# A change to a kernel

A Trainium2 kernel in Tile for eight cores. Each change is traced through the code before it is run; then its result is given, and at the end why.

## The inputs

From the reference program:

~~~python
D_MODEL = 1024
BATCH = 1
SEQ = 4096
DEPTH = 1
MEM_LEN = 256
EPS = 1e-6
LRU_WIDTH = D_MODEL
LRU_HEADS = 8
LRU_HEAD_DIM = LRU_WIDTH // LRU_HEADS
CONV_WIDTH = 4
LRU_C = 8.0
GLA_HEADS = 4
GLA_DV = D_MODEL // 8
GLA_DK = GLA_DV // 2
GLA_V_WIDTH = GLA_HEADS * GLA_DV
GLA_K_WIDTH = GLA_HEADS * GLA_DK
GLA_RANK = 16
GLA_TAU = 16.0
GLA_CHUNK = 64
XA_HEADS = 4
XA_HEAD_DIM = D_MODEL // 8
XA_WIDTH = XA_HEADS * XA_HEAD_DIM
MIX_WIDTH = LRU_WIDTH + GLA_V_WIDTH + XA_WIDTH
IN_SIZES = (LRU_WIDTH, GLA_K_WIDTH, GLA_K_WIDTH, GLA_V_WIDTH, GLA_RANK, XA_WIDTH, MIX_WIDTH)
IN_WIDTH = LRU_WIDTH + 2 * GLA_K_WIDTH + GLA_V_WIDTH + GLA_RANK + XA_WIDTH + MIX_WIDTH
kernel_name = "hybrid_rglru_gla_memxattn_parallel_heads"
_first_inputs = setup_float32
_narrow_inputs = setup_float32
~~~

The reference program's inputs, by name, type and shape, before any split over the cores:

~~~text
x: bfloat16 [1, 4096, 1024]
mem: bfloat16 [1, 256, 1024]
norm_g: bfloat16 [1, 1024]
mem_norm_g: bfloat16 [1, 1024]
w_in: bfloat16 [1, 1024, 4624]
conv_w: bfloat16 [1, 4, 1024]
conv_b: bfloat16 [1, 1024]
lru_w_a: bfloat16 [1, 8, 128, 128]
lru_b_a: bfloat16 [1, 8, 128]
lru_w_i: bfloat16 [1, 8, 128, 128]
lru_b_i: bfloat16 [1, 8, 128]
lru_lambda: bfloat16 [1, 1024]
gla_w_g2: bfloat16 [1, 16, 256]
gla_b_g: bfloat16 [1, 256]
gla_norm_g: bfloat16 [1, 512]
w_mem_kv: bfloat16 [1, 1024, 1024]
w_out: bfloat16 [1, 2048, 1024]
final_norm_g: bfloat16 [1024]
~~~

## The kernel

This version passes the check below. Lines that stand in the diff are not repeated here, as marked.

~~~python
import contextlib
import numpy as np
import concourse.bass as bass
from concourse import mybir
from concourse.libnrt import PhysicalAddress, get_dma_mask_from_physical, logical_to_physical_core_id
ACT = mybir.ActivationFunctionType
ALU = mybir.AluOpType
AX = mybir.AxisListType
F32 = mybir.dt.float32
F32R = mybir.dt.float32r
BF16 = mybir.dt.bfloat16
F16 = mybir.dt.float16
U8 = mybir.dt.uint8
ALL = ("core_a", "core_b", "hbm")
GROUPS = [list(range(8))]
T = 512
NB = 4
EPS = 1e-6
def input_shard_spec():
    return {"x": (None, ALL, None), "w_mem_kv": (None, None, ALL)}
def _tables():
    import ml_dtypes
    ident = np.eye(128, dtype=np.float32)
    j = np.arange(128)[:, None]
    i = np.arange(128)[None, :]
    cm = np.tile((j <= i).astype(np.uint8)[:, None, :], (1, 4, 1)).reshape(128, 512)
    sm = np.ones((128, 512), np.float32)
    sm[:, ::128] = 0.0
    rk = np.zeros((8, 128, 88), np.float32)
    for p in range(8):
        rk[p, :, p] = 1.0
        if p > 0:
            rk[p, :, 8 + p - 1] = 1.0
        rk[p, :, 16:24] = (np.arange(8) < p)
        for r in range(8):
            for r2 in range(8):
                rk[p, :, 24 + r * 8 + r2] = 1.0 if r < r2 < p else 0.0
    return ident.astype(ml_dtypes.bfloat16), ident.astype(np.float16), cm, sm, rk
def kernel(tc, ins, outs):
    nc = tc.nc
    es = contextlib.ExitStack()
    with es:
        E = mybir.EngineType
# ... lines 44 to 62 stand in the diff
    ps = es.enter_context(tc.psum_pool(name="ps", bufs=1))
    wpool = es.enter_context(tc.sbuf_pool(name="wp", bufs=5))
    wk = es.enter_context(tc.sbuf_pool(name="wk", bufs=2))
    lru_cm = tc.sbuf_pool(name="lru", bufs=1)
    lru = lru_cm.__enter__()
    early_cm = tc.sbuf_pool(name="early", bufs=1)
    early = early_cm.__enter__()
    def pt(shape, dt, tag, name):
        return ps.tile(shape, dt, tag=tag, bufs=4, name=name)
    xs = wpool.tile([128, NB, 1024], BF16, tag="w", name="xs")
    xv = ins["x"][0].rearrange("(b p) d -> p b d", p=128)
    for b in range(NB):
        nc.sync.dma_start(out=xs[:, b, :], in_=xv[:, b, :])
    eps_t = cst.tile([128, 1], F32, name="eps_t")
    nc.vector.memset(eps_t[:], EPS)
    warm = cst.tile([128, 1], F32, name="warm")
    nc.scalar.activation(warm[:], eps_t[:], ACT.Sqrt)
    identh = cst.tile([128, 128], F16, name="identh")
    nc.scalar.dma_start(out=identh[:], in_=identh_d[:])
    ngr = cst.tile([16, 128], BF16, name="ngr")
    nc.scalar.dma_start(out=ngr[0:8, :], in_=ins["norm_g"][:].rearrange("o (k p) -> (o k) p", p=128))
    nc.scalar.dma_start(out=ngr[8:16, :], in_=ins["mem_norm_g"][:].rearrange("o (k p) -> (o k) p", p=128))
    ident = cst.tile([128, 128], BF16, name="ident")
    nc.scalar.dma_start(out=ident[:], in_=ident_d[:])
    win = ins["w_in"][0].rearrange("(k p) n -> p k n", p=128)
    def load_w(c0, n, parts=1):
        t = wpool.tile([128, 8, n], BF16, tag="w", name=f"w{c0}")
        s = n // parts
        for i in range(parts):
            nc.sync.dma_start(out=t[:, :, i * s:(i + 1) * s], in_=win[:, :, c0 + i * s:c0 + (i + 1) * s])
        return t
    wu = [load_w(0, 512, 2)]
    memx = wpool.tile([128, 2, 1024], BF16, tag="w", name="memx")
    nc.sync.dma_start(out=memx[:], in_=ins["mem"][0].rearrange("(b p) d -> p b d", p=128))
    wkv = cst.tile([128, 8, 128], BF16, name="wkv")
    nc.sync.dma_start(out=wkv[:], in_=ins["w_mem_kv"][0].rearrange("(k p) n -> p k n", p=128))
    wu.append(load_w(512, 512))
    prow = cst.tile([128, 128], BF16, name="prow")
    nc.gpsimd.memset(prow[:], 0.0)
    PO = {}
    r0 = 0
    def prm(name, ap, n):
        nonlocal r0
        nc.gpsimd.dma_start(out=prow[r0:r0 + n, :], in_=ap)
        PO[name] = r0
        r0 += n
    prm("cb", ins["conv_b"][:].rearrange("o (k p) -> (o k) p", p=128), 8)
    prm("cw", ins["conv_w"][0].rearrange("w (k p) -> (w k) p", p=128), 32)
    prm("ba", ins["lru_b_a"][0], 8)
    prm("bi", ins["lru_b_i"][0], 8)
    prm("lam", ins["lru_lambda"][:].rearrange("o (k p) -> (o k) p", p=128), 8)
    prm("bg", ins["gla_b_g"][:].rearrange("o (k p) -> (o k) p", p=128), 2)
    prm("gn", ins["gla_norm_g"][:].rearrange("o (k p) -> (o k) p", p=128), 4)
    wa = cst.tile([128, 8, 128], BF16, name="wa")
    wi = cst.tile([128, 8, 128], BF16, name="wi")
    nc.gpsimd.dma_start(out=wa[:], in_=ins["lru_w_a"][0].rearrange("h i j -> i h j"))
    nc.gpsimd.dma_start(out=wi[:], in_=ins["lru_w_i"][0].rearrange("h i j -> i h j"))
    wg2 = cst.tile([16, 256], BF16, name="wg2")
    nc.gpsimd.dma_start(out=wg2[:], in_=ins["gla_w_g2"][0])
    wgl = cst.tile([128, 8, 16], BF16, name="wgl")
    nc.gpsimd.dma_start(out=wgl[:], in_=win[:, :, 2048:2064])
    sm = cst.tile([128, 512], F32, name="sm")
    nc.gpsimd.dma_start(out=sm[:], in_=sm_d[:])
    pid = nc.gpsimd.partition_id()
    rk = cst.tile([128, 88], F32, name="rk")
    nc.gpsimd.dma_start(out=rk[:], in_=rk_d[bass.ds(pid, 1), :, :].rearrange("o p f -> (o p) f"))
    cm = cst.tile([128, 512], U8, name="cm")
    nc.sync.dma_start(out=cm[:], in_=cm_d[:])
    wqk = load_w(1024, 512)
    wv = load_w(1536, 512)
    wgx = load_w(2064, 512)
    fng = cst.tile([128, 1024], BF16, name="fng")
    nc.sync.dma_start(out=fng[:], in_=ins["final_norm_g"][:].partition_broadcast(128))
    ones = cst.tile([128, 1], BF16, name="ones")
    nc.vector.memset(ones[:], 1.0)
    mhalf = cst.tile([128, 16], F32, name="mhalf")
    nc.vector.memset(mhalf[:], -0.5)
    kdz = cst.tile([128, 4, T], BF16, name="kdz")
    nc.gpsimd.memset(kdz[:], 0.0)
    att = cst.tile([128, 4, T], BF16, name="att")
    nc.gpsimd.memset(att[:], 0.0)
    sz = cst.tile([128, 4, 2, 128], BF16, name="sz")
    gam = cst.tile([128, 16], F32, name="gam")
    def rstd_of(ss, n):
        rs = wk.tile([128, 1], F32, tag="rs", bufs=4, name="rs")
        nc.scalar.activation(rs[:], ss, ACT.Sqrt, bias=eps_t[:], scale=1.0 / n)
        rr = wk.tile([128, 1], F32, tag="rr", bufs=8, name="rr")
        nc.vector.reciprocal(rr[:], rs[:])
        return rr
    def sumsq(src):
        junk = early.tile([128, 1024], BF16, tag="junk", bufs=1, name="junk")
        ss = wk.tile([128, 1], F32, tag="ss", bufs=4, name="ss")
# ... lines 155 to 161 stand in the diff
        tp = pt([128, 8, 128], F16, "aux", "tp")
        for k in range(8):
            nc.tensor.transpose(tp[:, k, :], h[:, k * 128:(k + 1) * 128], identh[:])
        return tp
    def g_evac(tp, g0, dst):
        g = gam[:, g0:g0 + 8].unsqueeze(2).to_broadcast([128, 8, 128])
# ... lines 168 to 176 stand in the diff
        for k in range(8):
            nc.tensor.matmul(pu[m][:, sl], lhsT=wu[0][:, k, m * 128:(m + 1) * 128], rhs=hT[:, k, sl],
                             start=(k == 0), stop=(k == 7))
    srcs = [(xs[:, b, :], 0, hT[:, :, b * 128:(b + 1) * 128]) for b in range(NB)]
    srcs += [(memx[:, b, :], 8, mT[:, :, b * 128:(b + 1) * 128]) for b in range(2)]
    tps = {}
    for b in range(7):
        if b < 6:
            h = scaled(srcs[b][0], sumsq(srcs[b][0]))
            tps[b] = h_T(h)
        if b == 3:
            u_half(0, 0)
            u_half(1, 0)
# ... lines 190 to 195 stand in the diff
    nc.tensor.transpose(pp[:], prow[:], ident[:])
    par = cst.tile([128, 128], F32, name="par")
    nc.vector.tensor_copy(par[:], pp[:])
    hb = cst.tile([128, 16], F32, name="hb")
    nc.vector.tensor_scalar(hb[:], par[:, PO["ba"]:PO["ba"] + 16], 0.5, None, ALU.mult)
    nbg = cst.tile([128, 2], F32, name="nbg")
    nc.vector.tensor_scalar(nbg[:], par[:, PO["bg"]:PO["bg"] + 2], -1.0, None, ALU.mult)
# ... lines 203 to 212 stand in the diff
    def proj(w, off, n=128):
        p = pt([n, T], F32, "mm", "pmm")
        for k in range(8):
            nc.tensor.matmul(p[:], lhsT=w[:, k, off:off + n], rhs=hT[:, k, :], start=(k == 0), stop=(k == 7))
        return p
    uT = lru.tile([128, 8, 3 + T], BF16, name="uT")
    mlt = uT[:, :, 3:]
    uc = lru.tile([128, 8, T], BF16, tag="uc", name="uc")
    aa = lru.tile([128, 8, T], F32, name="aa")
    bx = lru.tile([128, 8, T], BF16, name="bx")
    sumr = cst.tile([128, 8], F32, name="sumr")
    hs = cst.tile([128, 24], BF16, name="hs")
    tcv = {}
    def uevac(m, p):
        nc.scalar.copy(uT[:, m, 3:], p[:])
        nc.gpsimd.tensor_copy(hs[:, 3 * m:3 * m + 3], uT[:, m, T:T + 3])
        w0 = PO["cw"] + m
        t = lru.tile([128, T], BF16, tag="tcv", bufs=3, name="tcv")
        nc.gpsimd.tensor_scalar(t[:, 3:], uT[:, m, 3:T], par[:, w0:w0 + 1], col("cb", m), ALU.mult, ALU.add)
        tcv[m] = t
    def conv(*ms):
        for kk in range(1, 4):
            for m in ms:
                w0 = PO["cw"] + m
                dst = uc[:, m, 3:] if kk == 3 else tcv[m][:, 3:]
                nc.vector.scalar_tensor_tensor(dst, uT[:, m, 3 + kk:kk + T], par[:, w0 + 8 * kk:w0 + 8 * kk + 1], tcv[m][:, 3:], ALU.mult, ALU.add)
    def gates(m):
        pr = pt([128, T], F32, "aux", "pr")
        nc.tensor.matmul(pr[:, 3:], lhsT=wa[:, m, :], rhs=uc[:, m, 3:], start=True, stop=True)
        pi = pt([128, T], F32, "aux", "pi")
        nc.tensor.matmul(pi[:, 3:], lhsT=wi[:, m, :], rhs=uc[:, m, 3:], start=True, stop=True)
        return pr, pi
# ... lines 245 to 262 stand in the diff
    kvs = cst.tile([128, 256], F32R, name="kvs")
    nc.scalar.copy(kvs[:], kvp[:])
    kva = cst.tile([128, 8, 256], F32R, name="kva")
    G = {}
    for m in range(4, 8):
        p = proj(wu[1], (m - 4) * 128)
        uevac(m, p)
        G[m - 4] = gates(m - 4)
        if m >= 5:
            tanhs(m - 5, G[m - 5])
        if m % 2:
            conv(m - 1, m)
    with tc.collective(replica_groups=GROUPS, shared_outs=[kva[:]], sems=1) as cc:
        inc = cc.remote_dma_broadcast_einops(kva[:], kvs[:], remote_sem=cc.sems[0], repeat="R p f -> S p R f")
        cc.wait_inc(cc.sems[0], inc, acquire=[kva[:]])
    hr = cst.tile([128, 8, 24], BF16, name="hr")
# ... lines 279 to 351 stand in the diff
    halo = wk.tile([128, 24], F32, tag="halo", bufs=1, name="halo")
    nc.vector.tensor_reduce(halo[:], hsel[:], AX.X, ALU.add)
    nc.vector.tensor_copy(uT[:, :, 0:3], halo[:].rearrange("p (m c) -> p m c", c=3))
    ct = wk.tile([128, 2, 8, 3], F32, tag="ct", bufs=1, name="ct")
    def wcol(name, k=0, n=8):
        return par[:, PO[name] + k:PO[name] + k + n].unsqueeze(2).to_broadcast([128, n, 3])
    for kk in range(4):
        nc.vector.tensor_tensor(ct[:, 1], uT[:, :, kk:kk + 3], wcol("cw", 8 * kk), ALU.mult)
        nc.vector.tensor_tensor(ct[:, 0] if kk < 3 else uc[:, :, 0:3], ct[:, 1], wcol("cb") if kk == 0 else ct[:, 0], ALU.add)
    ph = pt([128, 2, 8, 3], F32, "aux", "ph")
    for m in range(8):
        nc.tensor.matmul(ph[:, 0, m, :], lhsT=wa[:, m, :], rhs=uc[:, m, 0:3], start=True, stop=True)
# ... lines 364 to 371 stand in the diff
    sr3 = wk.tile([128, 8], F32, tag="sr3", bufs=1, name="sr3")
    nc.vector.tensor_reduce(sr3[:], ct[:, 0], AX.X, ALU.add)
    nc.vector.tensor_tensor(sumr[:], sumr[:], sr3[:], ALU.add)
    apre = wk.tile([128, 8], F32, tag="apre", bufs=1, name="apre")
    nc.vector.tensor_tensor(apre[:], sumr[:], cc1[:], ALU.mult)
    nc.vector.tensor_tensor(apre[:], apre[:], ccT[:], ALU.add)
    nc.scalar.activation(ae[:, :, 0], apre[:], ACT.Exp)
    nc.vector.scalar_tensor_tensor(ct[:, 0], ct[:, 0], 1.0, cc1[:].unsqueeze(2).to_broadcast([128, 8, 3]), ALU.add, ALU.mult)
    nc.scalar.activation(aa[:, :, 0:3], ct[:, 0], ACT.Exp)
    nc.scalar.activation(ct[:, 1], ct[:, 0], ACT.Exp, scale=2.0)
    nc.vector.tensor_scalar(mlt[:, :, 0:3], ct[:, 1], -0.25, 0.25, ALU.mult, ALU.add)
    nc.vector.scalar_tensor_tensor(bx[:, :, 0:3], bx[:, :, 0:3], 1.0, uc[:, :, 0:3], ALU.add, ALU.mult)
    early_cm.__exit__(None, None, None)
    qx = cst.tile([128, 4, T], F32R, name="qx")
    def qx_tile(h):
        p = proj(wgx, h * 128)
        nc.scalar.copy(qx[:, h, :], p[:])
    krT = cst.tile([128, 2, 4, 128], BF16, name="krT")
    for t in range(2):
        tp = pt([128, 4, 128], F32, "aux", "ktp")
        for c in range(4):
            for hh in range(2):
                nc.tensor.matmul(tp[:, c, :], lhsT=kdz[:, 2 * t + hh, c * 128:(c + 1) * 128], rhs=ident[:], start=(hh == 0), stop=(hh == 1))
        nc.scalar.copy(krT[:, t], tp[:])
    kv = cst.tile([128, 4, 2, 128], BF16, name="kv")
    qx_tile(0)
    for c in range(4):
        pk = pt([128, 2, 256], F32, "aux", "pk")
        for t in range(2):
            nc.tensor.matmul(pk[:, t, :], lhsT=krT[:, t, c, :], rhs=vs[:, c, t * 256:(t + 1) * 256], start=True, stop=True)
        for hh in range(2):
            sl = slice(64 * hh, 64 * hh + 64)
            nc.vector.tensor_tensor(kv[sl, c], pk[sl, :, hh * 128:(hh + 1) * 128],
                                    sdec[sl, 1, :, c:c + 1].to_broadcast([64, 2, 128]), ALU.mult)
    st = cst.tile([128, 2, 128], F32, name="st")
    for c in range(1, 4):
        for t in range(2):
            nc.vector.scalar_tensor_tensor(st[:, t, :], kv[:, 0, t, :] if c == 1 else st[:, t, :], sdec[:, 2, t, c:c + 1], kv[:, c, t, :], ALU.mult, ALU.add)
    gs = cst.tile([128, 130], F32, name="gs")
    nc.vector.tensor_copy(gs[:, 0:128].bitcast(BF16), st[:].rearrange("p t v -> p (t v)"))
    nc.vector.tensor_copy(gs[:, 128:130], ld[:])
    gr = cst.tile([128, 8, 130], F32, name="gr")
    with tc.collective(replica_groups=GROUPS, shared_outs=[gr[:]], sems=1) as cc:
# ... lines 415 to 426 stand in the diff
    wg = {i: load_w(2576 + 512 * i, 512) for i in (2, 0, 1, 3)}
    def gproj(m):
# ... lines 429 to 452 stand in the diff
    for t in range(2):
        nc.vector.tensor_tensor(wl[:, t], rk[:, 24:88].rearrange("p (r s) -> p r s", s=8),
# ... lines 455 to 461 stand in the diff
        for t in range(2):
            g = gr[:, r, t * 64:(t + 1) * 64].bitcast(BF16)
            if r == 0:
                nc.vector.tensor_scalar(s_in[:, t, :], g, wr[:, t, 0:1], None, ALU.mult)
            else:
# ... lines 467 to 478 stand in the diff
        for c in range(4):
            cs = slice(c * 128, c * 128 + 128)
            nc.tensor.matmul(po[:, cs], lhsT=sz[hl, c, h // 2, :], rhs=qd[hl, h // 2, cs], start=(c == 0), stop=False)
        for c in range(4):
            cs = slice(c * 128, c * 128 + 128)
# ... lines 484 to 550 stand in the diff
                nc.tensor.matmul(pscr[:, i, :], lhsT=qx[:, 2 * hp + i, b * 128:(b + 1) * 128], rhs=kva[:, 2 * hp + i, :], start=True, stop=True)
# ... lines 552 to 558 stand in the diff
            rsm = wk.tile([128, 2], F32, tag="rsm", bufs=4, name="rsm")
            nc.vector.reciprocal(rsm[:], sums[:])
            for i in range(2):
# ... lines 562 to 573 stand in the diff
        pxo = pt([128, 4, 128], F32, "aux", "pxo")
        for h in range(4):
            for mb in range(2):
                nc.tensor.matmul(pxo[:, h, :], lhsT=vmm[:, mb, h, :], rhs=pT[:, h, mb, :], start=(mb == 0), stop=(mb == 1))
        bs = slice(b * 128, b * 128 + 128)
        nc.vector.tensor_tensor(sg[:, 12:16, bs], pxo[:], sg[:, 12:16, bs], ALU.mult)
    def op_mm(p, b, n, k0, k1):
        bs = slice(b * 128, b * 128 + 128)
# ... lines 582 to 621 stand in the diff
~~~

## The check

Each version is built for the chip and then run in the instruction-level simulator with its race detector on. The run must end, and the outputs must be finite and agree with the reference within bounds. A version can fail by a data race, a semaphore race, a deadlock, NaN or inf, wrong values, a read of memory that it has not written, or a refusal by the build. The simulator fills memory that was never written with NaN and refuses most reads of bytes that still belong to an earlier tile. Tile gives a tile its slot at its first write; tiles of one tag take their slots in the order in which the code first writes them, while other ready work may be reordered; a deadlock over slots is found when the kernel is built. The race detector takes semaphore waits and drains, with what follows from them, as order. Queue order serves between TensorE's matmuls and transposes, except in the row-tile case below; on another engine it does not order a compute instruction's write after an earlier compute instruction's read, whatever the distance. It also counts as data races, when nothing orders them, two engines on one PSUM bank and 32-partition quadrant, reads included; two matmuls from different row tiles of one tiling mode into one bank and quadrant; and two Pool instructions in which different Q7 cores both read or both write the same 16 partitions, the cores being counted from each operand's start partition. A wait on an engine's compute instruction covers its earlier compute instructions. Most reads of SBUF or PSUM bytes last written under another tensor's name are refused, padding included.

## Change 1, to the kernel above

~~~diff
--- before.py
+++ after.py
@@ -44,19 +44,18 @@
         es.enter_context(tc.manual_schedule(engines={E.PE, E.Activation, E.DVE}))
         _body(tc, nc, es, ins, outs[0])
 def _to_rank0(tc, cc, rec, src):
-    total = 0
-    masks = {}
     for arm in tc.SwitchCoreId([mybir.EngineType.Pool], n=128):
         rank = arm.logical % 8
-        dst = logical_to_physical_core_id(arm.logical - rank, arm.node_id_4, trn_type="TRN2")
-        mask = get_dma_mask_from_physical(int(arm) % 128, dst)
-        pa = PhysicalAddress.from_phys(dst)
-        masks[int(arm)] = mask
-        cc.remote_dma(rec[:, rank, :], src[:], remote_sem=cc.sems[0], pid=pa.pnc, routing_id=pa.rid, dma_engine_mask=mask)
+        group = [logical_to_physical_core_id(arm.logical - rank + r, arm.node_id_4, trn_type="TRN2") for r in range(8)]
+        mask = get_dma_mask_from_physical(group[rank], group[0])
+        pa = PhysicalAddress.from_phys(group[0])
+        for n in range(2):
+            cc.remote_dma(rec[:, rank, n * 512:(n + 1) * 512], src[:, n], remote_sem=cc.sems[n],
+                          pid=pa.pnc, routing_id=pa.rid, dma_engine_mask=mask)
         if rank == 0:
-            group = [logical_to_physical_core_id(arm.logical + r, arm.node_id_4, trn_type="TRN2") for r in range(8)]
-            n = sum(bin(get_dma_mask_from_physical(g, dst)).count("1") for g in group)
-            cc.wait_inc(cc.sems[0], n, acquire=[rec[:]])
+            inc = sum(bin(get_dma_mask_from_physical(g, group[0])).count("1") for g in group)
+            for n in range(2):
+                cc.wait_inc(cc.sems[n], inc, acquire=[rec[:, :, n * 512:(n + 1) * 512]])
 def _body(tc, nc, es, ins, out):
     ident_d, identh_d, cm_d, sm_d, rk_d = [nc.inline_tensor(a, name=f"tab{i}") for i, a in enumerate(_tables())]
     cst = es.enter_context(tc.sbuf_pool(name="cst", bufs=1))
@@ -155,7 +154,7 @@
         nc.scalar.activation(junk[:], src, ACT.Square, accum_out=ss[:])
         return rstd_of(ss[:], 1024)
     def scaled(src, rr):
-        h = early.tile([128, 1024], F16, tag="h", bufs=3, name="h")
+        h = early.tile([128, 1024], F16, tag="h", bufs=2, name="h")
         nc.vector.tensor_scalar(h[:], src, rr[:], None, ALU.mult)
         return h
     def h_T(h):
@@ -168,9 +167,7 @@
         nc.vector.tensor_tensor(dst, tp[:], g, ALU.mult)
     hT = cst.tile([128, 8, T], F16, name="hT")
     mT = early.tile([128, 8, 256], F16, name="mT")
-    pn = pt([128, 16], BF16, "aux", "pn")
-    nc.tensor.transpose(pn[:], ngr[:], ident[0:16, 0:16])
-    nc.vector.tensor_copy(gam[:], pn[:])
+    glr = cst.tile([16, T], BF16, name="glr")
     pu = [pt([128, T], F32, "mm", "pu") for _ in range(4)]
     def u_half(m, half):
         sl = slice(256 * half, 256 * half + 256)
@@ -190,6 +187,15 @@
         if b == 4:
             u_half(2, 0)
             u_half(3, 0)
+        if b == 1:
+            pn = pt([128, 16], BF16, "aux", "pn")
+            nc.tensor.transpose(pn[:], ngr[:], ident[0:16, 0:16])
+            nc.vector.tensor_copy(gam[:], pn[:])
+        if b == 5:
+            pg = pt([16, T], F32, "aux", "pg")
+            for k in range(8):
+                nc.tensor.matmul(pg[:], lhsT=wgl[:, k, :], rhs=hT[:, k, :], start=(k == 0), stop=(k == 7))
+            nc.scalar.copy(glr[:], pg[:])
         if b > 0:
             g_evac(tps[b - 1], srcs[b - 1][1], srcs[b - 1][2])
     pp = pt([128, 128], BF16, "aux", "pp")
@@ -203,10 +209,8 @@
     splam = cst.tile([128, 8], F32, name="splam")
     nc.scalar.activation(splam[:], par[:, PO["lam"]:PO["lam"] + 8], ACT.Softplus, scale=-1.0)
     cc1 = cst.tile([128, 8], F32, name="cc1")
-    cc2 = cst.tile([128, 8], F32, name="cc2")
     ccT = cst.tile([128, 8], F32, name="ccT")
     nc.vector.tensor_scalar(cc1[:], splam[:], -4.0, None, ALU.mult)
-    nc.vector.tensor_scalar(cc2[:], splam[:], -8.0, None, ALU.mult)
     nc.vector.tensor_scalar(ccT[:], splam[:], -4.0 * T, None, ALU.mult)
     def col(name, k=0):
         return par[:, PO[name] + k:PO[name] + k + 1]
@@ -245,18 +249,26 @@
     def tanhs(m, g):
         nc.scalar.activation(aa[:, m, 3:], g[0][:, 3:], ACT.Tanh, bias=hb[:, m:m + 1], scale=0.5, accum_out=sumr[:, m:m + 1])
         nc.scalar.activation(bx[:, m, 3:], g[1][:, 3:], ACT.Tanh, bias=hb[:, 8 + m:9 + m], scale=0.5)
-        nc.gpsimd.tensor_scalar(bx[:, m, 3:], bx[:, m, 3:], 1.0, None, ALU.add)
-        nc.gpsimd.tensor_tensor(bx[:, m, 3:], bx[:, m, 3:], uc[:, m, 3:], ALU.mult)
+    def bx0(m):
+        nc.vector.scalar_tensor_tensor(bx[:, m, 3:], bx[:, m, 3:], 1.0, uc[:, m, 3:], ALU.add, ALU.mult)
     def exps(m):
         a2 = lru.tile([128, T], F32, tag="a2", bufs=2, name="a2")
-        nc.scalar.activation(a2[:, 3:], aa[:, m, 3:], ACT.Exp, bias=cc2[:, m:m + 1], scale=cc2[:, m:m + 1])
         nc.scalar.activation(aa[:, m, 3:], aa[:, m, 3:], ACT.Exp, bias=cc1[:, m:m + 1], scale=cc1[:, m:m + 1])
+        nc.gpsimd.tensor_tensor(a2[:, 3:], aa[:, m, 3:], aa[:, m, 3:], ALU.mult)
         nc.gpsimd.tensor_scalar(mlt[:, m, 3:], a2[:, 3:], -0.25, 0.25, ALU.mult, ALU.add)
+    spl = lru.tile([128, 2, T], F32, tag="spl", name="spl")
     for m in range(4):
         u_half(m, 1)
+        if m == 0:
+            for t in range(2):
+                pl = pt([128, T], F32, "aux", "pl")
+                nc.tensor.matmul(pl[:], lhsT=wg2[:, t * 128:(t + 1) * 128], rhs=glr[:], start=True, stop=True)
+                nc.scalar.activation(spl[:, t, :], pl[:], ACT.Softplus, bias=nbg[:, t:t + 1], scale=-1.0)
         uevac(m, pu[m])
         if m % 2:
             conv(m - 1, m)
+    cum = cst.tile([128, 2, T], F32, name="cum")
+    nc.vector.tensor_tensor_scan(cum[:, 0, :], sm[:], spl[:, 0, :], 0.0, ALU.mult, ALU.add)
     kvp = pt([128, 256], F32, "aux", "kvp")
     for k in range(8):
         nc.tensor.matmul(kvp[:], lhsT=wkv[:, k, :], rhs=mT[:, k, :], start=(k == 0), stop=(k == 7))
@@ -279,73 +291,58 @@
     with tc.collective(replica_groups=GROUPS, shared_outs=[hr[:]], sems=1) as cc:
         inc = cc.remote_dma_broadcast_einops(hr[:], hs[:], remote_sem=cc.sems[0], repeat="R p f -> S p R f")
         cc.wait_inc(cc.sems[0], inc, acquire=[hr[:]])
-    spl = lru.tile([128, 2, T], F32, tag="spl", name="spl")
+    nc.vector.tensor_tensor_scan(cum[:, 1, :], sm[:], spl[:, 1, :], 0.0, ALU.mult, ALU.add)
     qs = lru.tile([128, 2, T], BF16, tag="qs", name="qs")
     ks = lru.tile([128, 2, T], BF16, tag="ks", name="ks")
     vs = cst.tile([128, 4, 512], BF16, name="vs")
-    glr = cst.tile([16, T], BF16, name="glr")
-    pg = proj(wgl, 0, 16)
-    tanhs(3, G[3])
-    nc.scalar.copy(glr[:], pg[:])
-    G[4] = gates(4)
-    exps(0)
-    pq0 = proj(wqk, 0)
-    tanhs(4, G[4])
-    pls = []
-    for t in range(2):
-        pl = pt([128, T], F32, "aux", "pl")
-        nc.tensor.matmul(pl[:], lhsT=wg2[:, t * 128:(t + 1) * 128], rhs=glr[:], start=True, stop=True)
-        pls.append(pl)
-    for t in range(2):
-        nc.scalar.activation(spl[:, t, :], pls[t][:], ACT.Softplus, bias=nbg[:, t:t + 1], scale=-1.0)
-    nc.scalar.activation(qs[:, 0, :], pq0[:], ACT.Copy, scale=0.125)
-    for i in range(5, 8):
-        G[i] = gates(i)
-        p = proj(wqk, 128 * (i - 4))
-        tanhs(i, G[i])
-        if i == 5:
-            nc.scalar.activation(qs[:, 1, :], p[:], ACT.Copy, scale=0.125)
-        else:
-            nc.scalar.copy(ks[:, i - 6, :], p[:])
-        exps(i - 4)
-    cum = cst.tile([128, 2, T], F32, name="cum")
-    for t in range(2):
-        nc.vector.tensor_tensor_scan(cum[:, t, :], sm[:], spl[:, t, :], 0.0, ALU.mult, ALU.add)
     c4 = cum[:].rearrange("p t (c i) -> p t c i", i=128)
     dm = spl
     sdec = cst.tile([128, 3, 2, 4], F32, name="sdec")
     dml = wk.tile([128, 2, 4], F32, tag="dml", bufs=1, name="dml")
-    nc.vector.tensor_tensor(dml[:], c4[:, :, :, 63], c4[:, :, :, 127], ALU.subtract)
+    eq = lru.tile([128, 2, T], BF16, tag="eq", name="eq")
+    ek = lru.tile([128, 2, T], BF16, tag="ek", name="ek")
     ld = cst.tile([128, 2], F32, name="ld")
-    nc.vector.tensor_reduce(ld[:], c4[:, :, :, 127], AX.X, ALU.add)
-    for t in range(2):
-        nc.vector.tensor_tensor(dm[:, t, :].rearrange("p (c i) -> p c i", i=128), c4[:, t],
-                                c4[:, t, :, 63:64].to_broadcast([128, 4, 128]), ALU.subtract)
+    qd = cst.tile([128, 2, T], BF16, name="qd")
+    for i in range(4):
+        if i == 0:
+            tanhs(3, G[3])
+        p = proj(wqk, 128 * i)
+        G[4 + i] = gates(4 + i)
+        if i < 2:
+            nc.vector.tensor_scalar(qs[:, i, :], p[:], 0.125, None, ALU.mult)
+        else:
+            nc.vector.tensor_copy(ks[:, i - 2, :], p[:])
+        tanhs(4 + i, G[4 + i])
+        exps(i)
+        if i == 0:
+            nc.vector.tensor_tensor(dml[:], c4[:, :, :, 63], c4[:, :, :, 127], ALU.subtract)
+            nc.vector.tensor_reduce(ld[:], c4[:, :, :, 127], AX.X, ALU.add)
+            for t in range(2):
+                nc.vector.tensor_tensor(dm[:, t, :].rearrange("p (c i) -> p c i", i=128), c4[:, t],
+                                        c4[:, t, :, 63:64].to_broadcast([128, 4, 128]), ALU.subtract)
+        if i == 1:
+            nc.scalar.activation(sdec[:, 0], c4[:, :, :, 63], ACT.Exp, scale=-1.0 / 16)
+            nc.scalar.activation(sdec[:, 1], dml[:], ACT.Exp, scale=1.0 / 16)
+            nc.scalar.activation(sdec[:, 2], c4[:, :, :, 127], ACT.Exp, scale=-1.0 / 16)
+        if i == 2:
+            nc.scalar.activation(ek[:], dm[:], ACT.Exp, scale=1.0 / 16)
+            nc.scalar.activation(eq[:], dm[:], ACT.Exp, scale=-1.0 / 16)
     def pv_tile(c):
         p = pt([128, T], F32, "mm", "pv")
         for k in range(8):
             nc.tensor.matmul(p[:], lhsT=hT[:, k, c * 128:(c + 1) * 128], rhs=wv[:, k, :], start=(k == 0), stop=(k == 7))
-        nc.scalar.copy(vs[:, c, :], p[:])
-    pv_tile(0)
-    nc.scalar.activation(sdec[:, 0], c4[:, :, :, 63], ACT.Exp, scale=-1.0 / 16)
-    nc.scalar.activation(sdec[:, 1], dml[:], ACT.Exp, scale=1.0 / 16)
-    nc.scalar.activation(sdec[:, 2], c4[:, :, :, 127], ACT.Exp, scale=-1.0 / 16)
-    eq = lru.tile([128, 2, T], BF16, name="eq")
-    ek = lru.tile([128, 2, T], BF16, name="ek")
-    nc.scalar.activation(ek[:], dm[:], ACT.Exp, scale=1.0 / 16)
-    exps(4)
-    pv_tile(1)
-    nc.scalar.activation(eq[:], dm[:], ACT.Exp, scale=-1.0 / 16)
-    exps(5)
-    qd = cst.tile([128, 2, T], BF16, name="qd")
+        nc.vector.tensor_copy(vs[:, c, :], p[:])
     for t in range(2):
         for hh in range(2):
             sl = slice(64 * hh, 64 * hh + 64)
             nc.vector.tensor_tensor(kdz[sl, 2 * t + hh, :], ks[sl, t, :], ek[sl, t, :], ALU.mult)
     for t in range(2):
         nc.vector.tensor_tensor(qd[:, t, :], qs[:, t, :], eq[:, t, :], ALU.mult)
-    pv_tile(2)
-    exps(6)
+    for c in range(4):
+        pv_tile(c)
+        exps(4 + c)
+        bx0(2 * c)
+        bx0(2 * c + 1)
     hsel = wk.tile([128, 24, 8], F32, tag="hsel", bufs=1, name="hsel")
     nc.vector.tensor_tensor(hsel[:], hr[:].rearrange("p r f -> p f r"),
                             rk[:, 8:16].unsqueeze(1).to_broadcast([128, 24, 8]), ALU.mult)
@@ -364,8 +361,6 @@
         nc.tensor.matmul(ph[:, 1, m, :], lhsT=wi[:, m, :], rhs=uc[:, m, 0:3], start=True, stop=True)
     nc.vector.scalar_tensor_tensor(ct[:].rearrange("p a m c -> p (a m) c"), ph[:].rearrange("p a m c -> p (a m) c"), 0.5,
                                    hb[:].unsqueeze(2).to_broadcast([128, 16, 3]), ALU.mult, ALU.add)
-    pv_tile(3)
-    exps(7)
     nc.scalar.activation(ct[:, 0], ct[:, 0], ACT.Tanh)
     nc.scalar.activation(bx[:, :, 0:3], ct[:, 1], ACT.Tanh)
     ae = cst.tile([128, 8, 2], F32, name="ae")
@@ -415,12 +410,6 @@
         inc = cc.remote_dma_broadcast_einops(gr[:], gs[:], remote_sem=cc.sems[0], repeat="R p f -> S p R f")
         cc.wait_inc(cc.sems[0], inc, acquire=[gr[:]])
     qx_tile(1)
-    for h in range(4):
-        pa = pt([128, T], F32, "aux", "pa")
-        for c in range(4):
-            cs = slice(c * 128, c * 128 + 128)
-            nc.tensor.matmul(pa[:, cs], lhsT=kdz[:, h, cs], rhs=qd[:, h // 2, cs], start=True, stop=True)
-        nc.vector.copy_predicated(att[:, h, :], cm[:], pa[:])
     qx_tile(2)
     qx_tile(3)
     sg = cst.tile([128, 16, T], BF16, name="sg")
@@ -429,24 +418,17 @@
         return proj(wg[m // 4], (m % 4) * 128)
     def silu(m, p):
         nc.scalar.activation(sg[:, m, :], p[:], ACT.Silu)
-    gp = {}
-    for m in (8, 9, 10, 11):
-        gp[m] = gproj(m)
     for m in range(8):
         nc.scalar.activation(mlt[:, m, :], mlt[:, m, :], ACT.Sqrt)
         nc.vector.tensor_tensor(bx[:, m, :], bx[:, m, :], mlt[:, m, :], ALU.mult)
         hj = lru.tile([128, T], F32, tag="hj", bufs=1, name="hj")
         nc.vector.tensor_tensor_scan(hj[:], aa[:, m, :], bx[:, m, :], 0.0, ALU.mult, ALU.add)
-        nc.vector.tensor_copy(ae[:, m, 1:2], hj[:, T - 1:T])
-    for m in (8, 9, 10, 11):
-        silu(m, gp[m])
+        nc.gpsimd.tensor_copy(ae[:, m, 1:2], hj[:, T - 1:T])
     ar = cst.tile([128, 9, 16], F32, name="ar")
     nc.gpsimd.memset(ar[:, 0, :], 0.0)
     with tc.collective(replica_groups=GROUPS, shared_outs=[ar[:, 1:9, :]], sems=1) as cc:
         inc = cc.remote_dma_broadcast_einops(ar[:, 1:9, :], ae[:].rearrange("p m e -> p (m e)"), remote_sem=cc.sems[0], repeat="R p f -> S p R f")
         cc.wait_inc(cc.sems[0], inc, acquire=[ar[:, 1:9, :]])
-    for m in range(0, 4):
-        silu(m, gproj(m))
     ldr = wk.tile([128, 2, 8], F32, tag="ldr", bufs=1, name="ldr")
     nc.vector.tensor_copy(ldr[:].rearrange("p t r -> p r t"), gr[:, :, 128:130])
     wl = wk.tile([128, 2, 8, 8], F32, tag="wl", bufs=1, name="wl")
@@ -455,7 +437,15 @@
                                 ldr[:, t, :].unsqueeze(1).to_broadcast([128, 8, 8]), ALU.mult)
     wr = wk.tile([128, 2, 8], F32, tag="wr", bufs=1, name="wr")
     nc.vector.tensor_reduce(wr[:], wl[:], AX.X, ALU.add)
+    for m in (8, 9, 10, 11, 0, 1):
+        silu(m, gproj(m))
     nc.scalar.activation(wr[:], wr[:], ACT.Exp, scale=-1.0 / 16)
+    for h in range(4):
+        pa = pt([128, T], F32, "aux", "pa")
+        for c in range(4):
+            cs = slice(c * 128, c * 128 + 128)
+            nc.tensor.matmul(pa[:, cs], lhsT=kdz[:, h, cs], rhs=qd[:, h // 2, cs], start=True, stop=True)
+        nc.vector.copy_predicated(att[:, h, :], cm[:], pa[:])
     nc.vector.tensor_tensor(wr[:], wr[:], rk[:, 16:24].unsqueeze(1).to_broadcast([128, 2, 8]), ALU.mult)
     s_in = wk.tile([128, 2, 128], F32, tag="s_in", bufs=1, name="s_in")
     for r in range(7):
@@ -467,12 +457,32 @@
                 nc.vector.scalar_tensor_tensor(s_in[:, t, :], g, wr[:, t, r:r + 1], s_in[:, t, :], ALU.mult, ALU.add)
     for c in range(4):
         for t in range(2):
-            nc.gpsimd.tensor_scalar(sz[:, c, t, :], s_in[:, t, :], sdec[:, 0, t, c:c + 1], None, ALU.mult)
+            nc.scalar.activation(sz[:, c, t, :], s_in[:, t, :], ACT.Copy, scale=sdec[:, 0, t, c:c + 1])
             if c < 3:
                 nc.vector.scalar_tensor_tensor(s_in[:, t, :], s_in[:, t, :], sdec[:, 2, t, c:c + 1], kv[:, c, t, :], ALU.mult, ALU.add)
+    for m in (2, 3, 4, 5):
+        silu(m, gproj(m))
+    arv = ar[:, 0:8, :].rearrange("p r (m e) -> p m r e", e=2)
+    sA = wk.tile([128, 8, 8], F32, tag="sA", bufs=1, name="sA")
+    sE = wk.tile([128, 8, 8], F32, tag="sE", bufs=1, name="sE")
+    nc.vector.tensor_copy(sA[:], arv[:, :, :, 0])
+    nc.vector.tensor_copy(sE[:], arv[:, :, :, 1])
+    sH = wk.tile([128, 8, 8], F32, tag="sH", bufs=1, name="sH")
+    nc.vector.tensor_tensor_scan(sH[:].rearrange("p m r -> p (m r)"), sA[:].rearrange("p m r -> p (m r)"),
+                                 sE[:].rearrange("p m r -> p (m r)"), 0.0, ALU.mult, ALU.add)
+    nc.vector.tensor_tensor(sH[:], sH[:], rk[:, 0:8].unsqueeze(1).to_broadcast([128, 8, 8]), ALU.mult)
+    h0 = cst.tile([128, 8], F32, name="h0")
+    nc.vector.tensor_reduce(h0[:], sH[:], AX.X, ALU.add)
+    def rescan(m):
+        hh_ = lru.tile([128, T], BF16, tag="hh", bufs=2, name="hh_")
+        nc.vector.tensor_tensor_scan(hh_[:], aa[:, m, :], bx[:, m, :], h0[:, m:m + 1], ALU.mult, ALU.add)
+        nc.vector.tensor_tensor(sg[:, m, :], hh_[:], sg[:, m, :], ALU.mult)
     osb = lru.tile([128, 4, T], BF16, tag="spl", name="osb")
     osq = lru.tile([128, 8, T], BF16, tag="uc", name="osq")
     pss = pt([128, 4, 4], F32, "aux", "pss")
+    def pss_mm(h):
+        for c in range(4):
+            nc.tensor.matmul(pss[:, h, c:c + 1], lhsT=osq[:, h, c * 128:(c + 1) * 128], rhs=ones[:], start=True, stop=True)
     for h in range(4):
         po = pt([128, T], F32, "aux", "po")
         hl = slice(64 * (h % 2), 64 * (h % 2) + 64)
@@ -484,67 +494,47 @@
             nc.tensor.matmul(po[:, cs], lhsT=vs[:, c, h * 128:(h + 1) * 128], rhs=att[:, h, cs], start=False, stop=(c == 3))
         nc.scalar.activation(osq[:, h], po[:], ACT.Square, scale=128 ** -0.5)
         nc.vector.scalar_tensor_tensor(osb[:, h], po[:], col("gn", h), sg[:, 8 + h, :], ALU.mult, ALU.mult)
-        p = gproj(4 + h)
-        for c in range(4):
-            nc.tensor.matmul(pss[:, h, c:c + 1], lhsT=osq[:, h, c * 128:(c + 1) * 128], rhs=ones[:], start=True, stop=True)
-        silu(4 + h, p)
+        rescan(h)
+        if h == 1:
+            silu(6, gproj(6))
+            pss_mm(0)
+            pss_mm(1)
+    silu(7, gproj(7))
+    pss_mm(2)
+    pss_mm(3)
+    vb = lru.tile([128, 4, 256], BF16, tag="qs", name="vb")
+    nc.gpsimd.tensor_copy(vb[:], kva[:, 4:8, :])
     ms = wk.tile([128, 16], F32, tag="ms", bufs=1, name="ms")
     nc.vector.tensor_scalar(ms[:], pss[:].rearrange("p h c -> p (h c)"), EPS, None, ALU.add)
     rst = wk.tile([128, 16], F32, tag="rst", bufs=1, name="rst")
     nc.gpsimd.tensor_tensor(rst[:], ms[:], mhalf[:], ALU.pow)
     rsb = wk.tile([128, 16], BF16, tag="rsb", bufs=1, name="rsb")
     nc.gpsimd.tensor_copy(rsb[:], rst[:])
-    def gla_norm(h):
+    rescan(4)
+    silu(12, gproj(12))
+    silu(13, gproj(13))
+    for h in range(4):
         pb = pt([128, T], F32, "aux", "pb")
         for c in range(4):
             nc.tensor.matmul(pb[:, c * 128:(c + 1) * 128], lhsT=rsb[:, 4 * h + c:4 * h + c + 1].to_broadcast([128, 128]), rhs=ident[:], start=True, stop=True)
         nc.vector.tensor_tensor(sg[:, 8 + h, :], osb[:, h], pb[:], ALU.mult)
-    for m in range(12, 14):
-        p = gproj(m)
-        for h in (2 * (m - 12), 2 * (m - 12) + 1):
-            gla_norm(h)
-        silu(m, p)
-    arv = ar[:, 0:8, :].rearrange("p r (m e) -> p m r e", e=2)
-    sA = wk.tile([128, 8, 8], F32, tag="sA", bufs=1, name="sA")
-    sE = wk.tile([128, 8, 8], F32, tag="sE", bufs=1, name="sE")
-    nc.vector.tensor_copy(sA[:], arv[:, :, :, 0])
-    nc.vector.tensor_copy(sE[:], arv[:, :, :, 1])
-    sH = wk.tile([128, 8, 8], F32, tag="sH", bufs=1, name="sH")
-    nc.vector.tensor_tensor_scan(sH[:].rearrange("p m r -> p (m r)"), sA[:].rearrange("p m r -> p (m r)"),
-                                 sE[:].rearrange("p m r -> p (m r)"), 0.0, ALU.mult, ALU.add)
-    nc.vector.tensor_tensor(sH[:], sH[:], rk[:, 0:8].unsqueeze(1).to_broadcast([128, 8, 8]), ALU.mult)
-    h0 = cst.tile([128, 8], F32, name="h0")
-    nc.vector.tensor_reduce(h0[:], sH[:], AX.X, ALU.add)
-    for m in range(8):
-        hh_ = lru.tile([128, T], BF16, tag="hh", bufs=2, name="hh_")
-        nc.vector.tensor_tensor_scan(hh_[:], aa[:, m, :], bx[:, m, :], h0[:, m:m + 1], ALU.mult, ALU.add)
-        nc.vector.tensor_tensor(sg[:, m, :], hh_[:], sg[:, m, :], ALU.mult)
-    for m in range(14, 16):
-        silu(m, gproj(m))
-    lru_cm.__exit__(None, None, None)
-    late = es.enter_context(tc.sbuf_pool(name="late", bufs=1, reuse_waits="tile"))
+    rescan(5)
+    vmm = cst.tile([128, 2, 4, 128], BF16, name="vmm")
+    pvt = pt([128, 2, 4, 128], BF16, "aux", "pvt")
+    for h in range(4):
+        for mb in range(2):
+            nc.tensor.transpose(pvt[:, mb, h, :], vb[:, h, mb * 128:(mb + 1) * 128], ident[:])
+    nc.scalar.copy(vmm[:], pvt[:])
     wo = []
     wov = ins["w_out"][0].rearrange("(k p) n -> p k n", p=128)
     for i in range(4):
         w = wpool.tile([128, 4, 1024], BF16, tag="w", name=f"wo{i}")
         nc.sync.dma_start(out=w[:], in_=wov[:, 4 * i:4 * i + 4, :])
         wo.append(w)
-    xr = late.tile([128, NB, 1024], BF16, name="xr")
-    nc.sync.dma_start(out=xr[:], in_=xv)
-    recs = [late.tile([128, 8, 1024], BF16, tag="rec", bufs=2, name="rec") for _ in range(2)]
-    for r in recs:
-        nc.gpsimd.memset(r[:], 0.0)
-    vb = late.tile([128, 4, 256], BF16, name="vb")
-    nc.scalar.copy(vb[:], kva[:, 4:8, :])
-    vmm = late.tile([128, 2, 4, 128], BF16, name="vmm")
-    pvt = pt([128, 2, 4, 128], BF16, "aux", "pvt")
-    for h in range(4):
-        for mb in range(2):
-            nc.tensor.transpose(pvt[:, mb, h, :], vb[:, h, mb * 128:(mb + 1) * 128], ident[:])
-    nc.scalar.copy(vmm[:], pvt[:])
     sc = 128 ** -0.5
     def xa_scores(b):
         pes = []
+        pe4 = late.tile([128, 2, 2, 256], BF16, tag="pe", bufs=2, name="pe4") if b else lru.tile([128, 2, 2, 256], BF16, tag="eq", name="pe4")
         for hp in range(2):
             pscr = pt([128, 2, 256], F32, "aux", "pscr")
             for i in range(2):
@@ -552,7 +542,7 @@
             nm = wk.tile([128, 2], F32, tag="nm", bufs=4, name="nm")
             nc.vector.tensor_reduce(nm[:], pscr[:], AX.X, ALU.max)
             nc.vector.tensor_scalar(nm[:], nm[:], -sc, None, ALU.mult)
-            pe = late.tile([128, 2, 256], BF16, tag="pe", bufs=4, name="pe")
+            pe = pe4[:, hp]
             sums = wk.tile([128, 2], F32, tag="sums", bufs=4, name="sums")
             for i in range(2):
                 nc.scalar.activation(pe[:, i, :], pscr[:, i, :], ACT.Exp, bias=nm[:, i:i + 1], scale=sc, accum_out=sums[:, i:i + 1])
@@ -562,12 +552,12 @@
                 nc.vector.tensor_scalar(pe[:, i, :], pe[:, i, :], rsm[:, i:i + 1], None, ALU.mult)
             pes.append(pe)
         return pes
-    def xa_T(pes):
+    def xa_T(pes, b):
         ptT = pt([128, 4, 2, 128], BF16, "aux", "ptT")
         for h in range(4):
             for mb in range(2):
                 nc.tensor.transpose(ptT[:, h, mb, :], pes[h // 2][:, h % 2, mb * 128:(mb + 1) * 128], ident[:])
-        pT = late.tile([128, 4, 2, 128], BF16, tag="pT", bufs=2, name="pT")
+        pT = late.tile([128, 4, 2, 128], BF16, tag="pT", bufs=2, name="pT") if b else lru.tile([128, 4, 2, 128], BF16, tag="ek", name="pT")
         nc.scalar.copy(pT[:], ptT[:])
         return pT
     def xa_pv(b, pT):
@@ -582,40 +572,50 @@
         for k in range(k0, k1):
             nc.tensor.matmul(p[:], lhsT=sg[:, k, bs], rhs=wo[k // 4][:, k % 4, n * 512:(n + 1) * 512], start=(k == 0), stop=(k == 15))
     pes = xa_scores(0)
+    rescan(6)
+    silu(14, gproj(14))
+    pT = xa_T(pes, 0)
+    silu(15, gproj(15))
+    xa_pv(0, pT)
+    rescan(7)
+    lru_cm.__exit__(None, None, None)
+    late = es.enter_context(tc.sbuf_pool(name="late", bufs=1, reuse_waits="tile"))
+    xr = late.tile([128, NB, 1024], BF16, name="xr")
+    nc.sync.dma_start(out=xr[:], in_=xv)
+    ov = out[0].rearrange("(r b p) d -> b p r d", r=8, p=128)
     for b in range(NB):
         z = late.tile([128, 1024], F32, tag="z", bufs=2, name="z")
+        zf = late.tile([128, 1024], F32, tag="zf", bufs=2, name="zf")
+        zo = late.tile([128, 2, 512], BF16, tag="zo", bufs=2, name="zo")
+        rec = late.tile([128, 8, 1024], BF16, tag="rec", bufs=2, name="rec")
         sz2 = wk.tile([128, 2], F32, tag="sz2", bufs=2, name="sz2")
         pz = [pt([128, T], F32, "mm", "pz") for _ in range(2)]
-        if b == 0:
-            op_mm(pz[0], b, 0, 0, 8)
-            pT = xa_T(pes)
-            op_mm(pz[1], b, 1, 0, 8)
-            xa_pv(0, pT)
-            op_mm(pz[0], b, 0, 8, 16)
-            op_mm(pz[1], b, 1, 8, 12)
-            pes = xa_scores(1)
-            op_mm(pz[1], b, 1, 12, 16)
-        else:
-            op_mm(pz[0], b, 0, 0, 8)
-            if b < NB - 1:
-                pes = xa_scores(b + 1)
-            op_mm(pz[0], b, 0, 8, 16)
-            op_mm(pz[1], b, 1, 0, 16)
+        more = b < NB - 1
         for n in range(2):
-            nc.vector.tensor_tensor(z[:, n * 512:(n + 1) * 512], pz[n][:], xr[:, b, n * 512:(n + 1) * 512], ALU.add)
+            ns = slice(n * 512, (n + 1) * 512)
+            if n == 0:
+                op_mm(pz[0], b, 0, 0, 6)
+                if more:
+                    pes = xa_scores(b + 1)
+                op_mm(pz[0], b, 0, 6, 16)
+            else:
+                op_mm(pz[1], b, 1, 0, 6)
+                if more:
+                    pT = xa_T(pes, b + 1)
+                op_mm(pz[1], b, 1, 6, 16)
+                if more:
+                    xa_pv(b + 1, pT)
+            nc.vector.tensor_tensor(z[:, ns], pz[n][:], xr[:, b, ns], ALU.add)
             jk = late.tile([128, 512], BF16, tag="jk", bufs=2, name="jk")
-            nc.scalar.activation(jk[:], z[:, n * 512:(n + 1) * 512], ACT.Square, scale=1.0 / 32, accum_out=sz2[:, n:n + 1])
-        if b < NB - 1:
-            pT = xa_T(pes)
-            xa_pv(b + 1, pT)
+            nc.scalar.activation(jk[:], z[:, ns], ACT.Square, scale=1.0 / 32, accum_out=sz2[:, n:n + 1])
+            nc.vector.tensor_tensor(zf[:, ns], z[:, ns], fng[:, ns], ALU.mult)
         ssz = wk.tile([128, 1], F32, tag="ssz", bufs=2, name="ssz")
         nc.vector.tensor_scalar(ssz[:], sz2[:, 0:1], sz2[:, 1:2], EPS, ALU.add, ALU.add)
         rr = wk.tile([128, 1], F32, tag="rr", bufs=8, name="rr")
         nc.gpsimd.tensor_tensor(rr[:], ssz[:], mhalf[:, 0:1], ALU.pow)
-        zo = late.tile([128, 1024], BF16, tag="zo", bufs=2, name="zo")
-        nc.vector.scalar_tensor_tensor(zo[:], z[:], rr[:], fng[:], ALU.mult, ALU.mult)
-        rec = recs[b % 2]
-        with tc.collective(replica_groups=GROUPS, shared_outs=[rec[:]], sems=1, alternate_barrier_sems=True) as cc:
+        nc.vector.tensor_scalar(zo[:, 0], zf[:, 0:512], rr[:], None, ALU.mult)
+        nc.scalar.activation(zo[:, 1], zf[:, 512:1024], ACT.Copy, scale=rr[:])
+        with tc.collective(replica_groups=GROUPS, shared_outs=[rec[:]], sems=2, alternate_barrier_sems=True) as cc:
             _to_rank0(tc, cc, rec, zo)
-        ov = out[0].rearrange("(r b p) d -> b p r d", r=8, p=128)
-        nc.sync.dma_start(out=ov[b], in_=rec[:])
+        for n in range(2):
+            nc.sync.dma_start(out=ov[b][:, :, n * 512:(n + 1) * 512], in_=rec[:, :, n * 512:(n + 1) * 512])
~~~

### Trace

1. Hunks in order.
- `_to_rank0`: one transfer on one semaphore becomes two 512-column halves on `cc.sems[0]` and `cc.sems[1]`; the mask now comes from `group[rank]`.
- `h` goes from 3 to 2 buffers.
- `pn` moves into the `b == 1` trip, `pg`/`glr` to `b == 5`, in aux.
- `cc2` goes; `exps` squares `aa` on Pool into `a2`; `bx0` is a separate DVE step.
- `spl`, `pl` and the `cum` scans move earlier.
- The q/k loop is rebuilt, with `qs`, `ks`, `vs` evacuated on DVE; `eq` and `ek` get tags.
- `pa` moves behind six gate tiles; `hj`'s last column is copied on Pool; `sz` is made on ACT.
- `rescan` and `pss_mm` are interleaved; `vb`, `pe4`, `pT` take lru tags; `vmm` goes to `cst`.
- The tail gains `zf`, a `[128,2,512]` `zo` and a `rec` per trip; `recs` and its memset go.

2. Is `gam` written before `g_evac` reads it? At b=1 `tps[1]` is transposed, then `nc.vector.tensor_copy(gam[:], pn[:])`, and then `g_evac(tps[0], ...)` on the same manually ordered DVE; Tile tracks the dependency. Aux holds `tps[0]`, `tps[1]` and `pn`: 3 of 4.

3. Does `pg` at b=5 see all 512 columns of `hT`? Trips 1, 2, 3 and 4 evacuate `srcs` 0 to 3, each 128 columns, so column 511 is written at b=4. Live aux tiles at b=5 are `tps[4]`, `tps[5]`, `pg`. With `h` at two buffers, trip 2 needs only the transposes of trip 0, already issued on PE.

4. `pl` comes after `u_half(0, 1)`. It reads `glr` (ACT copy at b=5) and `wg2`; the softplus reads `nbg`, written before by DVE. `cum[:, 0]` reads `spl[:, 0]` after it, and `cum[:, 1]` is scanned before `dm = spl` is overwritten at i=0. No read precedes its write.

5. `exps`: `aa` becomes exp(cc1·(t+1)), with cc1 = -4·splam. Its square is exp(-8·splam·(t+1)), which is what `cc2` gave. `tensor_tensor` on Pool has SBUF operands only, from partition 0. `mlt[:, m, 3:]` is `uT` columns 6 to 514; the halo step reads columns 0 to 5, so nothing it needs is overwritten.

6. Gate coverage: `tanhs(0..2)` run in the m=5..7 trips, `tanhs(3)` at i=0, `tanhs(4+i)` for i=0..3. `exps(i)` gives 0..3 and `exps(4 + c)` gives 4..7. `bx0(2 * c)` and `bx0(2 * c + 1)` give 0..7, before `bx` meets `mlt`. `uc[:, m, 3:]` still holds the convolution then, because `osq` takes tag "uc" later. Each trip's gates use two of the four aux slots, from `gates(2)` on freed by an earlier `tanhs`.

7. Could `hj` with one buffer stall? DVE's scan m+1 waits for Pool's copy of `hj[:, T - 1:T]`. Pool may be held by the `gr` collective, whose input `gs` is already computed ahead on DVE. The `gr` exchange needs nothing from `hj`, so there is no cycle.

8. `sz` on ACT with a per-partition `scale=sdec[...]`: the Trainium skill's ScalarE page gives scale as an immediate or a [128,1] pointer operand. `Copy` has its own operand handling, and its limits are not stated; a small doubt remains. The write-after-read of `s_in` crosses engines, so Tile adds a wait.

9. `rescan` order: h=0..3 needs `silu` 0..3, done in the (…,0,1) and (2,3,4,5) loops; 4 and 5 likewise; 6 follows `silu(6, ...)` at h=1, 7 follows `silu(7, ...)`. `pss` gets its slot after po0 and po1: three live, then po2 makes four, and po3 takes po0's, already read by ACT and DVE. `pss_mm` uses `start=True` on single columns without accumulation, so cleared bits do no harm.

10. Reused tags: `vb` (2048 bytes) after `qs`, last read in `qd`; `pe4` after `eq`, 2048 bytes; `pT` after `ek`, 2048 bytes. All are wholly written before being read. `late` is named only where `b` is nonzero, after it is assigned. `wo0..wo3` take the slots of `wgx`, `wg[2]`, `wg[0]`, `wg[1]`; `wg[3]` keeps the fifth for m=12..15. No slot cycle.

11. Space: `cst` gains `vmm`, 2048 bytes, and early loses one `h`, 2048 bytes. Late is 32768+8192+4096+4096+8192+8192+4096+2048 = 71680. Lru plus early is about 64.6 KB (8240+8192+16384+8192+3072+4096+4096+8192+2048+2048 = 64560) plus 10240, so about 74800. Late fits inside that.

12. Tail arithmetic: `zf` = z·fng, then times `rr`, equals the old product. `ov[b][:, :, n * 512:...]` and `rec[:, :, n * 512:...]` are both [128,8,512]. Each semaphore gets one transfer per rank, and rank 0 waits for the sum of the mask bits on each, so the counts agree.

13. Who writes `rec`? The only writers printed are `cc.remote_dma(rec[:, rank, ...], src[:, n], ..., pid=pa.pnc, ...)`, with `pa = PhysicalAddress.from_phys(group[0])`. Every rank r sends into core 0's `rec[:, r]`. On rank 0 all 8·1024 columns arrive, and the waits stand under `if rank == 0`. On ranks 1 to 7 nothing arrives in the local `rec`, and nothing is waited for.

14. Who reads it? `nc.sync.dma_start(out=ov[b][...], in_=rec[...])` stands outside the switch, so all eight cores run it. Before, `nc.gpsimd.memset(r[:], 0.0)` gave ranks 1 to 7 zeros under that tile's name. The diff deletes that loop, and no other line fills `rec` locally.

15. Does anything else close this? `shared_outs=[rec[:]]` declares the region as an output, so Tile can give it a slot and order it, but it moves no bytes on rank 3, say. Late opens after `lru_cm.__exit__`, so the 16384 bytes per partition of `rec` at b=0 lie over space of lru or early tiles such as `aa` or `bx`, or space never written. On rank 3 the store therefore reads bytes last written under another name, or NaN fill. Trip 2, a fresh tile in the same slot, has the same gap.

16. Weighing. Slots, sums, gate coverage and semaphore counts close. The `Copy` with pointer scale is a minor doubt at build time. The `rec` read on ranks 1 to 7 occurs on every schedule, at the first output store of b=0, unless the check overlooks the non-root cores or counts `shared_outs` as a write. The forecast is a refused read of stale or unwritten memory.

Verdict before the run: it reads memory that it has not written, or goes out of bounds (chance of passing: 17 in 100).

### Result

The version read memory that it had not written, or went out of bounds.

~~~text
concourse.bass_interp.WorkerFailure: Worker process crashed during simulation: 5 (exit code 1), 8 (exit code 1)
Worker 5 raised RuntimeError: Attempt to read data for sbuf tensor rec_1343 (id: 174) accessed memory that's potentially conflicting with
- aa_364 (line 225, id: 75)
- bx_365 (line 226, id: 76)
- osb_1088 (line 480, id: 143)
~~~

## Trying a fix

Steps 13 to 15 found this. Worker 5 fails on `rec_1343`, whose slot holds bytes last written as `aa_364`, `bx_365` and `osb_1088`; only core 0 receives data. The deleted memset of two persistent tiles must return, ahead of the loop, so every core's store reads its own written bytes.

~~~diff
--- before.py
+++ after.py
@@ -583,4 +583,7 @@
     xr = late.tile([128, NB, 1024], BF16, name="xr")
     nc.sync.dma_start(out=xr[:], in_=xv)
+    recs = [late.tile([128, 8, 1024], BF16, tag="rec", bufs=2, name="rec") for _ in range(2)]
+    for r in recs:
+        nc.gpsimd.memset(r[:], 0.0)
     ov = out[0].rearrange("(r b p) d -> b p r d", r=8, p=128)
     for b in range(NB):
@@ -588,5 +591,5 @@
         zf = late.tile([128, 1024], F32, tag="zf", bufs=2, name="zf")
         zo = late.tile([128, 2, 512], BF16, tag="zo", bufs=2, name="zo")
-        rec = late.tile([128, 8, 1024], BF16, tag="rec", bufs=2, name="rec")
+        rec = recs[b % 2]
         sz2 = wk.tile([128, 2], F32, tag="sz2", bufs=2, name="sz2")
         pz = [pt([128, T], F32, "mm", "pz") for _ in range(2)]
~~~

Both tiles are wholly written under their own names after `rescan(7)`, and trips 2 and 3 reuse them, so the stores of all four trips read written bytes on every core. The late total stays at 71680 bytes. The memsets must wait for the last readers of `aa` and `bx`, which need nothing from them. The remaining risk is a fault that the crash hid, most likely in the two-semaphore exchange or the reused lru tags. Chance of passing: 80 in 100.

The patched version passed the check.

The pass confirms that the unwritten `rec` was the fault that stopped the run; the patched version was not run on a chip. The patch cures it: ranks 1 to 7 now store zeros from `rec`, as before the change. It gives up the fresh `rec` per trip and brings back two whole-tile Pool memsets. A memset of each fresh `rec` before its collective was another place. The halved exchange passed only together with the rest.

## Why change 1 failed

The rule comes from the check: most reads of SBUF or PSUM bytes last written under another tensor's name are refused, the store's read of `rec` here among them. Declaring a region in `shared_outs` writes nothing into it. Before the change, the memset of both `recs` tiles gave every core bytes under the tile's own name, and the later trips reused those two tiles.

On a chip, ranks 1 to 7 of the failing version would copy leftover bytes into their own `out`. The patched version writes zeros there. By the code only the checker objects; not run on a chip.

The trace in hindsight. Steps 13 to 15 decided it.

One step is partly false. Step 13 says that on ranks 1 to 7 "nothing is waited for". The store follows the join, so it waits there for the largest total over the arms, and the join pads the count up to it; the wait is met without data. The conclusion stands.

The byte sums in step 11 recount to 71680, 64560, 10240 and about 74800. The pass of the patched version settles step 8's doubt about `ACT.Copy` with a pointer `scale`, and the slot, space and semaphore closures, within the simulator.

To carry over. When only some cores receive into a buffer that every core reads, list for each other core which instruction writes the bytes read, under that tile's name, before the read. Do so again when a change removes a fill or replaces the filled tile by a fresh one.
